# A change to a kernel

A Trainium2 kernel in Tile for eight cores. Each change is traced through the code before it is run; then its result is given, and at the end why.

## The inputs

From the reference program:

~~~python
D_MODEL = 2048
BATCH = 1
SEQ = 256
DEPTH = 2
CHUNK = 64
N_MIXERS = 2
HEAD_DIM = 64
N_HEADS = D_MODEL // HEAD_DIM
N_KV_HEADS = N_HEADS // 8
GROUP = N_HEADS // N_KV_HEADS
WINDOW = 128
WINDOW_CHUNKS = WINDOW // CHUNK
QKV_DIM = (N_HEADS + 2 * N_KV_HEADS) * HEAD_DIM
ROPE_THETA = 10000.0
LRU_WIDTH = D_MODEL
GATE_BLOCKS = 8
GATE_BLOCK_W = LRU_WIDTH // GATE_BLOCKS
CONV_WIDTH = 4
LRU_C = 8.0
D_FF = 4 * D_MODEL
NORM_EPS = 1e-6
NEG_INF = -1e30
kernel_name = "hybrid_swa_sink_rglru_sqrelu_trunk"
_drawn_inputs = setup_float32
def setup_float32(seed: int = 0) -> dict:
    key = jax.random.key(0)
    ks = iter(jax.random.split(key, 32))
    n_a = (DEPTH + N_MIXERS - 1) // N_MIXERS
    n_b = DEPTH // N_MIXERS
    f32 = jnp.float32
    def nrm(shape, fan_in):
        return jax.random.normal(next(ks), shape, f32) * (fan_in ** -0.5)
    def small(shape, s=0.01):
        return jax.random.normal(next(ks), shape, f32) * s
    x = jax.random.normal(next(ks), (BATCH, SEQ, D_MODEL), f32)
    mix_norm = 1.0 + small((DEPTH, D_MODEL), 0.05)
    mlp_norm = 1.0 + small((DEPTH, D_MODEL), 0.05)
    final_norm = 1.0 + small((D_MODEL,), 0.05)
    a_w_qkv = nrm((n_a, D_MODEL, QKV_DIM), D_MODEL)
    a_b_qkv = small((n_a, QKV_DIM))
    a_sinks = jax.random.normal(next(ks), (n_a, N_HEADS), f32) * 0.5
    a_w_o = nrm((n_a, N_HEADS * HEAD_DIM, D_MODEL), N_HEADS * HEAD_DIM)
    a_b_o = small((n_a, D_MODEL))
    b_w_in = nrm((n_b, D_MODEL, 2 * LRU_WIDTH), D_MODEL)
    b_b_in = small((n_b, 2 * LRU_WIDTH))
    b_conv_w = nrm((n_b, CONV_WIDTH, LRU_WIDTH), CONV_WIDTH)
    b_conv_b = small((n_b, LRU_WIDTH))
    b_gate_a_w = nrm((n_b, GATE_BLOCKS, GATE_BLOCK_W, GATE_BLOCK_W), GATE_BLOCK_W)
    b_gate_a_b = small((n_b, LRU_WIDTH))
    b_gate_x_w = nrm((n_b, GATE_BLOCKS, GATE_BLOCK_W, GATE_BLOCK_W), GATE_BLOCK_W)
    b_gate_x_b = small((n_b, LRU_WIDTH))
    u = jax.random.uniform(next(ks), (n_b, LRU_WIDTH), f32, 0.9, 0.999)
    base = u ** (1.0 / LRU_C)
    b_lambda = jnp.log(base) - jnp.log1p(-base)
    b_w_out = nrm((n_b, LRU_WIDTH, D_MODEL), LRU_WIDTH)
    b_b_out = small((n_b, D_MODEL))
    mlp_w_up = nrm((DEPTH, D_MODEL, D_FF), D_MODEL)
    mlp_w_down = nrm((DEPTH, D_FF, D_MODEL), D_FF)
    return {"x": x, "mix_norm": mix_norm, "mlp_norm": mlp_norm, "final_norm": final_norm,
            "a_w_qkv": a_w_qkv, "a_b_qkv": a_b_qkv, "a_sinks": a_sinks, "a_w_o": a_w_o, "a_b_o": a_b_o,
            "b_w_in": b_w_in, "b_b_in": b_b_in, "b_conv_w": b_conv_w, "b_conv_b": b_conv_b,
            "b_gate_a_w": b_gate_a_w, "b_gate_a_b": b_gate_a_b, "b_gate_x_w": b_gate_x_w,
            "b_gate_x_b": b_gate_x_b, "b_lambda": b_lambda, "b_w_out": b_w_out, "b_b_out": b_b_out,
            "mlp_w_up": mlp_w_up, "mlp_w_down": mlp_w_down}
def setup_float32(seed=0):
    import zlib
    import numpy as np
    out = dict(_drawn_inputs(seed))
    spreads = {}
    factors = {'a_b_qkv': 3.539,
     'a_sinks': 8.0,
     'a_b_o': 3.611,
     'b_b_in': 3.978,
     'b_conv_b': 3.937,
     'b_gate_a_b': 64.0,
     'b_gate_x_b': 29.208,
     'b_b_out': 8.0}
    for name, (base, spread) in spreads.items():
        noise = np.random.default_rng([zlib.crc32(name.encode()), seed]).standard_normal(out[name].shape)
        drawn = base * np.exp(spread * noise) if base else spread * noise
        out[name] = __import__('jax').numpy.asarray(drawn.astype(out[name].dtype))
    for name, factor in factors.items():
        out[name] = (out[name] * factor).astype(out[name].dtype)
    return out
def setup_inputs():
    return {k: jnp.asarray(v).astype(jnp.bfloat16) for k, v in setup_float32(0).items()}
~~~

## The kernel

This version passes the check below. Parts that the changes do not touch are left out, as marked.

~~~python
import numpy as np
import ml_dtypes
import concourse.bass as bass
import concourse.tile as tile
from concourse import mybir
BF = mybir.dt.bfloat16
F32 = mybir.dt.float32
ALU = mybir.AluOpType
ACT = mybir.ActivationFunctionType
AX = mybir.AxisListType
D = 2048
KT = D // 128
T = 128
DIMS8 = ("core_a", "core_b", "hbm")
def input_shard_spec():
    return {
# ... lines 17 to 23 left out
        "b_gate_a_b": (None, DIMS8),
        "b_gate_x_w": (None, DIMS8, None, None),
        "b_gate_x_b": (None, DIMS8),
        "b_lambda": (None, DIMS8),
        "b_w_out": (None, None, DIMS8),
        "b_b_out": (None, DIMS8),
# ... lines 30 to 32 left out
def _rope_tables():
    half = 32
    freqs = 10000.0 ** (-np.arange(half, dtype=np.float32) / half)
    ang = np.arange(256, dtype=np.float32)[:, None] * freqs[None, :].astype(np.float32)
    c, s = np.cos(ang), np.sin(ang)
    return np.concatenate([c, c, -s, s], axis=1).astype(np.float32)
def kernel(tc: tile.TileContext, ins: dict, outs: list) -> None:
    nc = tc.nc
    out = outs[0]
    groups = [list(range(8))]
    pe, dve, act, pool = nc.tensor, nc.vector, nc.scalar, nc.gpsimd
# ... lines 44 to 49 stand in the diff
        tc.sbuf_pool(name="tmp", bufs=1) as tp,
        tc.psum_pool(name="psm", bufs=5) as pm,
        tc.psum_pool(name="pss", bufs=3) as psm,
# ... lines 53 to 62 stand in the diff
            if depth and len(chain) >= depth:
                tc.add_manual_dep(d.ins, chain[-depth].ins.name,
                                  mybir.DependencyInfo(mybir.DependencyClass.Sync, mybir.DependencyReason.DATA),
                                  reason="limits the loads in flight")
            chain.append(d)
            return d
        xt = [sb.tile([128, D], BF, name=f"x{t}", tag=f"y{t}") for t in range(2)]
        x = ins["x"]
        g0row = sb.tile([16, 128], BF, name="g0row")
        ident = sb.tile([128, 128], BF, name="ident")
        identf = sb.tile([128, 128], F32, name="identf")
        wqkv = wp.tile([128, KT, 384], BF, name="wqkv", tag="wA")
        wqv = ins["a_w_qkv"][0].rearrange("(k p) c -> p k c", p=128)
        bqkv = sb.tile([128, 384], BF, name="bqkv")
        bq = ins["a_b_qkv"]
# ... lines 78 to 84 stand in the diff
        mask = sb.tile([128, 1024], BF, name="mask")
        pool.memset(mask[:], 0.0)
        pool.memset(mask[0:1, 0:64], 1.0)
        pool.memset(mask[32:33, 64:128], 1.0)
        pool.memset(mask[0:1, 128:640].rearrange("p (h k) -> p h k", h=4)[:, :, 64:128], -1e30)
# ... lines 90 to 92 left out
        ones_bf = sb.tile([128, 1], BF, name="ones_bf")
        pool.memset(ones_bf[:], 1.0)
        ones_f = sb.tile([128, 128], F32, name="ones_f")
        pool.memset(ones_f[:], 1.0)
        epsb = sb.tile([128, 1], F32, name="epsb")
        pool.memset(epsb[:], 1e-6)
        kz = [sb.tile([128, 2, 128], BF, name=f"kz{t}") for t in range(2)]
        vz = [sb.tile([128, 2, 128], BF, name=f"vz{t}") for t in range(2)]
        vhi = sb.tile([64, 2, 128], BF, name="vhi")
        for z in (*kz, *vz, vhi):
            pool.memset(z[:], 0.0)
        act.dma_start(out=ident[:], in_=ident_dram[:, :])
        act.dma_start(out=g0row[:], in_=ins["mix_norm"][0, :].rearrange("(k p) -> k p", p=128))
# ... lines 106 to 111 left out
        nc.sync.dma_start(out=bqkv[:, 0:256], in_=bq[0:1, bass.ds(pid_sp * 256, 256)].broadcast_to([128, 256]))
        nc.sync.dma_start(out=bqkv[:, 256:320], in_=bq[0:1, bass.ds((pid_sp // 2) * 64 + 2048, 64)].broadcast_to([128, 64]))
        nc.sync.dma_start(out=bqkv[:, 320:384], in_=bq[0:1, bass.ds((pid_sp // 2) * 64 + 2304, 64)].broadcast_to([128, 64]))
        nc.sync.dma_start(out=rope2[:], in_=rope_dram[:, :].rearrange("(t p) c -> p t c", p=128))
        nc.sync.dma_start(out=xt[1][:], in_=x[0, 128:256, :])
        pool.dma_start(out=sink[:], in_=ins["a_sinks"][0:1, :].broadcast_to([128, 4]))
        wo = wp.tile([128, KT, 256], BF, name="wo")
        wov = ins["a_w_o"][0].rearrange("(k p) c -> p k c", p=128)
        for i in range(2):
            wload(wo[:, 8 * i:8 * i + 8, :], wov[:, 8 * i:8 * i + 8, :])
        def prow_load(r, ap, n=2):
            pool.dma_start(out=prow[r:r + n, :], in_=ap)
        def rows(ap):
            return ap.rearrange("(j p) -> j p", p=128)
        pool.dma_start(out=xs2[:], in_=x[0, :, bass.ds(pid_gp * 256, 256)].rearrange("(t p) c -> p t c", p=128))
        prow_load(0, ins["mix_norm"][1, bass.ds(pid_gp * 256, 256)].rearrange("(j p) -> j p", p=128))
        prow_load(2, ins["mlp_norm"].rearrange("l (j p) -> (l j) p", p=128), 4)
        prow_load(6, rows(ins["a_b_o"][0, :]))
        prow_load(8, ins["b_b_in"][0, bass.ds(pid_gp * 256, 256)].rearrange("(j p) -> j p", p=128))
# ... lines 131 to 140 stand in the diff
            for i in range(8):
                b, q = i // 4, i % 4
                w = wp.tile([128, 4, 512], BF, name=f"up{l}_{i}", tag=f"up{i}")
                wload(w[:], v[:, 4 * q:4 * q + 4, 512 * b:512 * b + 512], depth)
                ts.append(w)
            return ts
        def load_dn(l, depth):
            ts = []
            v = ins["mlp_w_down"][l].rearrange("(m p) c -> p m c", p=128)
            for c in range(4):
                w = wp.tile([128, 8, 512], BF, name=f"dn{l}_{c}", tag=f"dn{c}")
                for i in range(2):
                    wload(w[:, 4 * i:4 * i + 4, :], v[:, 4 * i:4 * i + 4, 512 * c:512 * c + 512], depth)
                ts.append(w)
            return ts
        up = [None, None]
        dn = [None, None]
        up[0] = load_up(0, 2)
        nc.sync.dma_start(out=identf[:], in_=identf_dram[:, :])
        dn[0] = load_dn(0, 2)
        win = wp.tile([128, KT, 512], BF, name="win", tag="wA")
        wiv = ins["b_w_in"][0].rearrange("(k p) c -> p k c", p=128)
        for i in range(2):
            for c in range(2):
                wload(win[:, 8 * i:8 * i + 8, 256 * c:256 * c + 256],
                      wiv[:, 8 * i:8 * i + 8, bass.ds(pid_sp * 256 + 2048 * c, 256)], 2)
        gaw = wp.tile([128, 2, 256], BF, name="gaw")
# ... lines 168 to 178 stand in the diff
        pg = psm.tile([128, 16], BF, name="pg", tag="s")
        pe.transpose(pg[:], g0row[:], ident[0:16, 0:16])
        g0 = sb.tile([128, 16], F32, name="g0")
        dve.tensor_copy(g0[:], pg[:])
        def mmt(name):
            return pm.tile([128, 512], F32, name=name, tag="m")
        with tc.collective(replica_groups=groups, shared_outs=shared, sems=32) as cc:
            sem_i = [0]
            def send(dst, src, pattern, kind):
                s = cc.sems[sem_i[0]]
                sem_i[0] += 1
# ... lines 190 to 198 stand in the diff
                junk = tp.tile([128, D], BF, name="junk", tag="junk", bufs=1)
                ssq = tp.tile([128, 1], F32, name="ssq0", tag="ssq0")
                act.activation(junk[:], xt[t][:], ACT.Square, accum_out=ssq[:])
                lnv = tp.tile([128, 1], F32, name="lnv", tag="lnv")
                act.activation(lnv[:], ssq[:], ACT.Ln, scale=1.0 / D, bias=epsb[:])
                s1 = tp.tile([128, 1], F32, name="s1", tag="s1", bufs=2)
                act.activation(s1[:], lnv[:], ACT.Exp, scale=-0.5)
                qst[t] = s1
            def qkv_trans(t, b):
                pt = psm.tile([128, 8, 128], BF, name="pt", tag="s")
                for i in range(8):
                    k = b * 8 + i
                    pe.transpose(pt[:, i, :], xt[t][:, k * 128:(k + 1) * 128], ident[:])
                dve.tensor_tensor(xgT[t][:, 8 * b:8 * b + 8, :], pt[:],
                                  g0[:, 8 * b:8 * b + 8].unsqueeze(2).broadcast_to([128, 8, 128]), ALU.mult)
            def warm(n):
                pw = mmt("warm")
                for i in range(n):
                    pe.matmul(pw[:], mask[:, 0:128], mask[:, 128:640], start=(i == 0), stop=(i == n - 1))
            def qkv_mm(t):
                s1 = qst[t]
                pq = mmt("pq")
                for k in range(KT):
                    pe.matmul(pq[:, 0:384], xgT[t][:, k, :], wqkv[:, k, :], start=(k == 0), stop=(k == KT - 1))
                qk = tp.tile([128, 384], F32, name="qk", tag="sg")
                dve.scalar_tensor_tensor(qk[:], pq[:, 0:384], s1[:], bqkv[:], ALU.mult, ALU.add)
                v5 = qk[:, 0:320].rearrange("p (h two d) -> p h two d", h=5, two=2)
                ta = tp.tile([128, 5, 2, 32], F32, name="ta", tag="pr")
                tb = tp.tile([128, 5, 2, 32], F32, name="tb", tag="eg")
                cosb = rope[t][:, 0:64].unsqueeze(1).broadcast_to([128, 5, 64])
# ... lines 229 to 252 left out
            def attn_scores(t):
                qT = qst[t]
                m4 = tp.tile([128, 4], F32, name="m4", tag="m4")
                sc = []
                if t == 0:
                    ps = mmt("ps0")
# ... lines 259 to 262 left out
                    sc = [ps[:, h * 128:(h + 1) * 128] for h in range(4)]
                    W = 128
                else:
                    W = 192
                    for g in range(2):
                        ps = mmt(f"ps1{g}")
                        pe.matmul(ps[:, 0:384], mask[:, 0:128], mask[:, 640:1024], start=True, stop=False)
                        ps2 = ps[:, 0:384].rearrange("p (i k) -> p i k", i=2)
                        pe.matmul(ps2[:, :, 0:64], qT[:, g, :], kz[0][:, :, 64:128], start=False, stop=False)
                        pe.matmul(ps2[:, :, 64:192], qT[:, g, :], kz[1][:], start=False, stop=True)
                        dve.tensor_reduce(m4[:, 2 * g:2 * g + 2], ps[:, 0:384].rearrange("p (h k) -> p h k", h=2), AX.X, ALU.max)
                        sc += [ps[:, i * 192:(i + 1) * 192] for i in range(2)]
                mx = tp.tile([128, 4], F32, name="mx", tag="mx")
                dve.scalar_tensor_tensor(mx[:], m4[:], 0.125, sink[:], ALU.mult, ALU.max)
                nm = tp.tile([128, 4], F32, name="nm", tag="nm")
                dve.tensor_scalar(nm[:], mx[:], -1.0, None, ALU.mult)
                sd = tp.tile([128, 4], F32, name="sd", tag="sd")
                dve.tensor_tensor(sd[:], sink[:], mx[:], ALU.subtract)
                att[t] = (sc, nm, sd, W)
            def attn_exp(t):
                sc, nm, sd, W = att[t]
                es = tp.tile([128, 4], F32, name="es", tag="es")
                P = tp.tile([128, 4, W], F32, name="P", tag="junk", bufs=1)
                sm = tp.tile([128, 4], F32, name="sm", tag="sm")
                for h in range(4):
                    act.activation(P[:, h, :], sc[h], ACT.Exp, scale=0.125, bias=nm[:, h:h + 1], accum_out=sm[:, h:h + 1])
                act.activation(es[:], sd[:], ACT.Exp)
                den = tp.tile([128, 4], F32, name="den", tag="den")
                dve.tensor_tensor(den[:], sm[:], es[:], ALU.add)
                rd = tp.tile([128, 4], F32, name="rd", tag="rd")
                dve.reciprocal(rd[:], den[:])
                Pb = tp.tile([128, 4, W], BF, name="Pb", tag="Pb", bufs=2)
                dve.tensor_tensor(Pb[:], P[:], rd[:].unsqueeze(2).broadcast_to([128, 4, W]), ALU.mult)
                att[t] = Pb
            def attn_pv(t):
# ... lines 298 to 310 stand in the diff
                    act.activation(PT0[:], pt0[:], ACT.Copy)
                po = psm.tile([128, 2, 128], F32, name="po", tag="s")
                for j in range(2):
                    if t == 1:
                        for i in range(2):
                            pe.matmul(po[:, j, :], vhi[:, i, :], PT0[:, 2 * j + i, :], start=(i == 0), stop=False)
                    for i in range(2):
                        pe.matmul(po[:, j, :], vz[t][:, i, :], PT1[:, 2 * j + i, :], start=(t == 0 and i == 0), stop=(i == 1))
                ao = tp.tile([128, 256], BF, name="ao", tag="ao", bufs=2)
# ... lines 320 to 326 stand in the diff
                dve.tensor_copy(cols[:], pp[:])
                for t in range(2):
                    px = psm.tile([128, 2, T], BF, name="px", tag="s")
                    for j in range(2):
                        pe.transpose(px[:, j, :], xs[t][:, j * 128:(j + 1) * 128], ident[:])
                    for j in range(2):
                        dve.tensor_scalar(xb[t][:, j, :], px[:, j, :], cols[:, 6 + j:7 + j], None, ALU.add)
            h = [[sb.tile([128, 2, T], F32, name=f"h{i}_{t}") for t in range(2)] for i in range(2)]
            def ssq_send(i, t, ht):
                sq = tp.tile([128, 2, T], BF, name="sq", tag="sq", bufs=2)
                act.activation(sq[:], ht[:], ACT.Square)
                pq = psm.tile([128, 1], F32, name="pssq", tag="s")
                for j in range(2):
                    pe.matmul(pq[:], sq[:, j, :], ones_bf[:], start=(j == 0), stop=(j == 1))
                act.activation(ssq_src[i][t][:], pq[:], ACT.Copy)
                gather_small(ssq_dst[i][t], ssq_src[i][t])
            def gather_small(dst, src):
                send(dst[:].unsqueeze(2), src[:], "R p f -> S p R f", "repeat")
            def ms_col(i, t):
                tot = tp.tile([128, 1], F32, name="tot", tag="tot")
                dve.tensor_reduce(tot[:], ssq_dst[i][t][:], AX.X, ALU.add)
                ms = tp.tile([128, 1], F32, name="ms", tag="ms")
                dve.tensor_scalar(ms[:], tot[:], 1.0 / D, 1e-6, ALU.mult, ALU.add)
                return ms
            def rsqrt_col(i, t):
                ms = ms_col(i, t)
                ln = tp.tile([128, 1], F32, name="lnr", tag="lnr")
                act.activation(ln[:], ms[:], ACT.Ln)
                s = tp.tile([128, 1], F32, name="sr", tag="sr")
                act.activation(s[:], ln[:], ACT.Exp, scale=-0.5)
                return s
            def bcast_row(col, name):
                dg = tp.tile([128, 128], F32, name="dg", tag="dg")
                dve.tensor_scalar(dg[:], identf[:], col[:], None, ALU.mult)
                pb = psm.tile([128, 128], F32, name="pb", tag="s")
                pe.matmul(pb[:], ones_f[:], dg[:], start=True, stop=True)
                b = tp.tile([128, 128], F32, name=name, tag=name)
                act.activation(b[:], pb[:], ACT.Copy)
# ... lines 365 to 371 stand in the diff
                ht = hout
                dve.tensor_tensor(ht[:], po[:], resid[:], ALU.add)
                hg = tp.tile([128, 256], BF, name="hg", tag="hg", bufs=2)
                for j in range(2):
                    dve.tensor_scalar(hg[:, j * 128:(j + 1) * 128], ht[:, j, :], cols[:, gc + j:gc + j + 1], None, ALU.mult)
                gather(Fb[1][t], hg)
                ssq_send(i_ssq, t, ht)
            hids = {}
            def up_evac(ps, l, t, b):
                if b == 0:
                    hids[l, t] = sb.tile([128, 8, T], BF, name=f"hid{l}_{t}", tag=f"hid{t}")
                r = tp.tile([128, 512], F32, name="relu", tag="relu", bufs=2)
                act.activation(r[:], ps[:], ACT.Relu)
                dve.tensor_tensor(hids[l, t][:, 4 * b:4 * b + 4, :], ps[:].rearrange("p (m f) -> p m f", m=4),
# ... lines 386 to 410 stand in the diff
                    pe.matmul(ps[:].rearrange("p a b -> p (a b)"), ident[:], Fb[0][t][:, r, :], start=(r == 0), stop=(r == 7))
                tm = tp.tile([128, 2, T], F32, name="tm", tag="tm")
                dve.tensor_tensor(tm[:], ps[:], s2b[:].unsqueeze(1).broadcast_to([128, 2, T]), ALU.mult)
                dve.tensor_tensor(hnew[:], tm[:], hprev[:], ALU.add)
            def mlp_scale(i, t):
                ms = ms_col(i, t)
                s2 = tp.tile([128, 1], F32, name="s2", tag="s2")
                dve.reciprocal(s2[:], ms[:])
                return bcast_row(s2, f"s2b{t}")
# ... lines 420 to 429 stand in the diff
                dve.tensor_tensor(ab[:], lam, nl[:], ALU.min)
                e = tp.tile([128, 2], F32, name="el", tag="el")
                act.activation(e[:], ab[:], ACT.Exp)
                l1 = tp.tile([128, 2], F32, name="l1", tag="l1")
                act.activation(l1[:], e[:], ACT.Ln, bias=1.0)
                mxl = tp.tile([128, 2], F32, name="mxl", tag="mxl")
                dve.tensor_scalar(mxl[:], nl[:], 0.0, None, ALU.max)
# ... lines 437 to 465 stand in the diff
                    act.activation(xcb[:, j, :], xc[:, j, :], ACT.Copy)
# ... lines 467 to 478 stand in the diff
                act.activation(y2[:], yc[:], ACT.Square)
                dve.scalar_tensor_tensor(y2[:], y2[:], 1.0 / 0.044715, yc[:], ALU.add, ALU.mult)
                e = tp.tile([128, 2, T], F32, name="eg2", tag="eg2")
                act.activation(e[:], y2[:], ACT.Exp, scale=-1.5957691216057308 * 0.044715)
                act.activation(e[:], e[:], ACT.Ln, bias=1.0)
                act.activation(e[:], e[:], ACT.Exp, scale=-1.0)
                dve.tensor_tensor(yb[:], yb[:], e[:], ALU.mult)
# ... lines 486 to 518 stand in the diff
                    init = 0.0 if t == 0 else hs[j][:, T - 1:T]
                    dve.tensor_tensor_scan(hs[j][:, t * T:(t + 1) * T], a[:, j, :], u[:, j, :], init, ALU.mult, ALU.add)
                    dve.tensor_tensor(ho[:, j * T:(j + 1) * T], hs[j][:, t * T:(t + 1) * T], yb[:, j, :], ALU.mult)
                gather(Fb[0][t], ho)
            def send_h2(t):
                hg = tp.tile([128, 256], BF, name="hg2", tag="hg", bufs=2)
                for j in range(2):
                    dve.tensor_scalar(hg[:, j * 128:(j + 1) * 128], h[1][t][:, j, :], cols[:, j:j + 1], None, ALU.mult)
# ... lines 527 to 547 stand in the diff
                qkv_trans(0, 0)
                qkv_trans(0, 1)
                warm(14)
                qkv_mm(0)
# ... lines 552 to 559 left out
                qkv_mm(1)
                proj_stage(0, wo, Fb[0][0], xb[0], 2, h[0][0], 0)
                qkv_heads(1)
                attn_scores(1)
# ... lines 564 to 611 stand in the diff
~~~

## The check

Each version is built for the chip and then run in the instruction-level simulator with its race detector on. The run must end, and the outputs must be finite and agree with the reference within bounds. A version can fail by a data race, a semaphore race, a deadlock, NaN or inf, wrong values, a read of memory that it has not written, or a refusal by the build. The simulator fills memory that was never written with NaN and refuses most reads of bytes that still belong to an earlier tile. Tile gives a tile its slot at its first write; tiles of one tag take their slots in the order in which the code first writes them, while other ready work may be reordered; a deadlock over slots is found when the kernel is built.

## Change 1, to the kernel above

~~~diff
--- before.py
+++ after.py
@@ -44,6 +44,10 @@
     rope_dram = nc.inline_tensor(_rope_tables(), name="rope_tab")
     ident_dram = nc.inline_tensor(np.eye(128).astype(ml_dtypes.bfloat16), name="ident_bf")
     identf_dram = nc.inline_tensor(np.eye(128).astype(np.float32), name="ident_f")
+    bk = np.zeros((2, 256), np.float32)
+    bk[0, 0:128] = 1.0
+    bk[1, 128:256] = 1.0
+    blk_dram = nc.inline_tensor(bk.astype(ml_dtypes.bfloat16), name="blk_ones")
     with (
         tc.sbuf_pool(name="wp", bufs=1) as wp,
         tc.sbuf_pool(name="sb", bufs=1) as sb,
@@ -53,10 +57,11 @@
     ):
         pid_sp = nc.sync.partition_id()
         pid_gp = nc.gpsimd.partition_id()
-        Fb = [[sb.tile([128, 8, 256], BF, name=f"F{i}_{t}") for t in range(2)] for i in range(2)]
+        Ff = [[sb.tile([128, 2080], BF, name=f"F{i}_{t}") for t in range(2)] for i in range(2)]
+        Fb = [[Ff[i][t][:, 0:2048].rearrange("p (r f) -> p r f", r=8) for t in range(2)] for i in range(2)]
         ssq_src = [[sb.tile([128, 1], F32, name=f"qs{i}_{t}") for t in range(2)] for i in range(4)]
         ssq_dst = [[sb.tile([128, 8], F32, name=f"qd{i}_{t}") for t in range(2)] for i in range(4)]
-        shared = [f[:] for fl in Fb for f in fl] + [q[:] for ql in ssq_dst for q in ql]
+        shared = [f[:] for fl in Ff for f in fl] + [q[:] for ql in ssq_dst for q in ql]
         chain = []
         def wload(out_ap, in_ap, depth=3):
             d = nc.sync.dma_start(out=out_ap, in_=in_ap)
@@ -78,7 +83,7 @@
         rope2 = sb.tile([128, 2, 128], F32, name="rope2")
         rope = [rope2[:, t, :] for t in range(2)]
         sink = sb.tile([128, 4], BF, name="sink")
-        NR = 30
+        NR = 26
         prow = sb.tile([NR, 128], BF, name="prow")
         xs2 = sb.tile([128, 2, 256], BF, name="xs2")
         xs = [xs2[:, t, :] for t in range(2)]
@@ -131,10 +136,13 @@
         prow_load(10, ins["b_b_in"][0, bass.ds(pid_gp * 256 + 2048, 256)].rearrange("(j p) -> j p", p=128))
         prow_load(12, ins["b_conv_w"][0].rearrange("w (j p) -> (w j) p", p=128), 8)
         prow_load(20, rows(ins["b_conv_b"][0, :]))
-        prow_load(22, rows(ins["b_gate_a_b"][0, :]))
-        prow_load(24, rows(ins["b_gate_x_b"][0, :]))
-        prow_load(26, rows(ins["b_lambda"][0, :]))
-        prow_load(28, rows(ins["b_b_out"][0, :]))
+        grow = sb.tile([2, 2, 128], BF, name="grow")
+        blk = sb.tile([2, 256], BF, name="blk")
+        pool.dma_start(out=grow[:, 0, :], in_=rows(ins["b_gate_a_b"][0, :]))
+        pool.dma_start(out=grow[:, 1, :], in_=rows(ins["b_gate_x_b"][0, :]))
+        pool.dma_start(out=blk[:], in_=blk_dram[:, :])
+        prow_load(22, rows(ins["b_lambda"][0, :]))
+        prow_load(24, rows(ins["b_b_out"][0, :]))
         def load_up(l, depth):
             ts = []
             v = ins["mlp_w_up"][l].rearrange("(k p) c -> p k c", p=128)
@@ -168,11 +176,11 @@
         gxw = wp.tile([128, 2, 256], BF, name="gxw")
         wload(gaw[:], ins["b_gate_a_w"][0, 0].rearrange("(k p) c -> p k c", p=128), 2)
         wload(gxw[:], ins["b_gate_x_w"][0, 0].rearrange("(k p) c -> p k c", p=128), 2)
-        up[1] = load_up(1, 2)
         wout = wp.tile([128, KT, 256], BF, name="wout")
         wtv = ins["b_w_out"][0].rearrange("(k p) c -> p k c", p=128)
         for i in range(2):
             wload(wout[:, 8 * i:8 * i + 8, :], wtv[:, 8 * i:8 * i + 8, :], 2)
+        up[1] = load_up(1, 2)
         dn[1] = load_dn(1, 2)
         fg = sb.tile([128, D], BF, name="fg")
         wload(fg[:], ins["final_norm"][:].unsqueeze(0).broadcast_to([128, D]), 2)
@@ -190,9 +198,9 @@
                 inc = cc.remote_dma_broadcast_einops(dst, src, remote_sem=s, **{kind: pattern})
                 cc.wait_inc(s, inc, acquire=[dst])
             def gather(dst, src):
-                send(dst[:], src[:], "R p f -> S p R f", "repeat")
+                send(dst, src[:], "R p f -> S p R f", "repeat")
             def alltoall(dst, src):
-                send(dst[:], src[:], "R p S f -> S p R f", "rearrange")
+                send(dst, src, "R p S f -> S p R f", "rearrange")
             xgT = [sb.tile([128, KT, T], BF, name=f"xgT{t}", tag=f"xg{t}") for t in range(2)]
             qst = {}
             def qkv_stats(t):
@@ -298,13 +306,13 @@
                 Pb = att[t]
                 W = 128 if t == 0 else 192
                 o = W - 128
-                PT1 = tp.tile([128, 4, 128], BF, name="PT1", tag="PT1")
+                PT1 = tp.tile([128, 4, 128], BF, name="PT1", tag="yc")
                 pt = psm.tile([128, 4, 128], BF, name="ptp", tag="s")
                 for h in range(4):
                     pe.transpose(pt[:, h, :], Pb[:, h, o:o + 128], ident[:])
                 dve.tensor_copy(PT1[:], pt[:])
                 if t == 1:
-                    PT0 = tp.tile([64, 4, 128], BF, name="PT0", tag="PT0", bufs=1)
+                    PT0 = tp.tile([64, 4, 128], BF, name="PT0", tag="tm", bufs=1)
                     pt0 = psm.tile([64, 4, 128], BF, name="ptp0", tag="s")
                     for h in range(4):
                         pe.transpose(pt0[:, h, :], Pb[:, h, 0:64], ident[:])
@@ -320,7 +328,7 @@
                 dve.tensor_copy(ao[:], po[:].rearrange("p a b -> p (a b)"))
                 gather(Fb[0][t], ao)
             cols = sb.tile([128, NR], F32, name="cols")
-            xb = [sb.tile([128, 2, T], F32, name=f"xb{t}") for t in range(2)]
+            xb = [sb.tile([128, 2, T], F32, name=f"xb{t}", tag=f"xb{t}") for t in range(2)]
             def setup_cols():
                 pp = psm.tile([128, NR], BF, name="pp", tag="s")
                 pe.transpose(pp[:], prow[:], ident[0:NR, 0:NR])
@@ -365,7 +373,7 @@
                 return b
             def proj_stage(t, w, src, resid, gc, hout, i_ssq):
                 po = psm.tile([128, 2, T], F32, name="pproj", tag="s")
-                sv = src[:].rearrange("p r (j f) -> p (r j) f", j=2)
+                sv = src.rearrange("p r (j f) -> p (r j) f", j=2)
                 for j in range(2):
                     for k in range(KT):
                         pe.matmul(po[:, j, :], w[:, k, j * 128:(j + 1) * 128], sv[:, k, :], start=(k == 0), stop=(k == KT - 1))
@@ -386,25 +394,91 @@
                                   r[:].rearrange("p (m f) -> p m f", m=4), ALU.mult)
             def up_half(l, t, b):
                 ps = mmt("upx")
-                sv = Fb[1][t][:].rearrange("p r (j f) -> p (r j) f", j=2)
+                sv = Fb[1][t].rearrange("p r (j f) -> p (r j) f", j=2)
                 for k in range(KT):
                     for m in range(4):
                         pe.matmul(ps[:, m * 128:(m + 1) * 128], up[l][4 * b + k // 4][:, k % 4, m * 128:(m + 1) * 128], sv[:, k, :],
                                   start=(k == 0 and m == 0), stop=(k == KT - 1 and m == 3))
                 up_evac(ps, l, t, b)
             ys = {}
-            def down(l, t, c):
+            def down(l, t, c, mid=None):
                 if c == 0:
                     ys[l, t] = sb.tile([128, 8, 256], BF, name=f"y{l}_{t}", tag=f"y{t}")
                 y, hid = ys[l, t], hids[l, t]
                 ps = mmt("dn")
                 for i in range(4):
+                    if i == 2 and mid is not None:
+                        mid()
                     for m in range(8):
                         pe.matmul(ps[:, i * 128:(i + 1) * 128], dn[l][c][:, m, i * 128:(i + 1) * 128], hid[:, m, :],
                                   start=(m == 0), stop=(m == 7))
                 act.activation(y[:, 2 * c:2 * c + 2, :].rearrange("p a b -> p (a b)"), ps[:], ACT.Copy)
                 if c == 3:
-                    alltoall(Fb[0][t], y)
+                    alltoall(Fb[0][t], y[:])
+            def down_tok(t, q, p):
+                l = 1
+                if p == 0 and q == 0:
+                    ys[l, t] = sb.tile([128, 2, 8, 128], BF, name=f"yt{t}", tag=f"y{t}")
+                y, hid = ys[l, t][:, q, :, :], hids[l, t]
+                ps = mmt("dn")
+                for i in range(2):
+                    for m in range(8):
+                        w = dn[l][2 * p + i][:, m, :].rearrange("p (s f) -> p s f", s=2)[:, :, 128 * q:128 * q + 128]
+                        pe.matmul(ps[:, i * 256:(i + 1) * 256].rearrange("p (s f) -> p s f", s=2), hid[:, m, :], w,
+                                  start=(m == 0), stop=(m == 7))
+                act.activation(y[:, 4 * p:4 * p + 4, :].rearrange("p a b -> p (a b)"), ps[:], ACT.Copy)
+                if p == 1:
+                    alltoall(Ff[0][t][:, 1024 * q:1024 * q + 1024].rearrange("p (r f) -> p r f", r=8), y)
+            htok = {}
+            def htok_stage(t):
+                pt = psm.tile([128, 2, 128], F32, name="pht", tag="s")
+                for j in range(2):
+                    pe.transpose(pt[:, j, :], h[0][t][:, j, :], identf[:])
+                htok[t] = sb.tile([128, 2, 128], F32, name=f"htok{t}", tag=f"xb{t}")
+                act.activation(htok[t][:], pt[:], ACT.Copy)
+            def mlp_scale_col(i, t):
+                ms = ms_col(i, t)
+                s2 = tp.tile([128, 1], F32, name="s2c", tag=f"s2c{t}")
+                dve.reciprocal(s2[:], ms[:])
+                return s2
+            mf = {}
+            def fin_sum(t, q, s2):
+                ps = psm.tile([128, 128], F32, name="ysum", tag="s")
+                pv = Ff[0][t][:, 1024 * q:1024 * q + 1024].rearrange("p (r f) -> p r f", r=8)
+                for r in range(8):
+                    pe.matmul(ps[:], ident[:], pv[:, r, :], start=(r == 0), stop=(r == 7))
+                hn = tp.tile([128, 128], F32, name="hn", tag="hn", bufs=2)
+                dve.scalar_tensor_tensor(hn[:], ps[:], s2[:], htok[t][:, q, :], ALU.mult, ALU.add)
+                hb = tp.tile([128, 130], BF, name="hb", tag="hb", bufs=2)
+                sq = tp.tile([128, 128], F32, name="sqf", tag="sqf")
+                act.activation(sq[:], hn[:], ACT.Square, accum_out=hb[:, 128:130].bitcast(F32))
+                dve.tensor_copy(hb[:, 0:128], hn[:])
+                dst = Ff[1][t][:, 1040 * q:1040 * q + 1040].rearrange("p (r f) -> p r f", r=8)
+                gather(dst, hb)
+            def fin_mul(t, q):
+                if not mf:
+                    mf[0] = wp.tile([128, 2, 2, 8, 128], F32, name="mf", tag="wA")
+                dst = Ff[1][t][:, 1040 * q:1040 * q + 1040].rearrange("p (r f) -> p r f", r=8)
+                dve.tensor_tensor(mf[0][:, t, q, :, :], dst[:, :, 0:128],
+                                  fg[:].rearrange("p (r q f) -> p r q f", r=8, q=2)[:, :, q, :], ALU.mult)
+            def fin_out(t):
+                tot = tp.tile([128, 1], F32, name="totf", tag="totf")
+                sv = Ff[1][t][:].bitcast(F32).rearrange("p (n f) -> p n f", n=16)[:, :, 64]
+                dve.tensor_reduce(tot[:], sv, AX.X, ALU.add)
+                ln = tp.tile([128, 1], F32, name="lnf", tag="lnf")
+                act.activation(ln[:], tot[:], ACT.Ln, scale=1.0 / D, bias=epsb[:])
+                sc = tp.tile([128, 1], F32, name="scf", tag="scf")
+                act.activation(sc[:], ln[:], ACT.Exp, scale=-0.5)
+                ot = sb.tile([128, 8, 2, 128], BF, name=f"ot{t}", tag=f"xg{t}")
+                for b in range(2):
+                    src = mf[0][:, t, :, 4 * b:4 * b + 4, :].rearrange("p q r f -> p r q f")
+                    dst = ot[:, 4 * b:4 * b + 4, :, :]
+                    if b == 0:
+                        dve.tensor_scalar(dst, src, sc[:], None, ALU.mult)
+                    else:
+                        act.activation(dst, src, ACT.Copy, scale=sc[:])
+                    nc.sync.dma_start(out=out[0, t * 128:(t + 1) * 128, b * 1024:(b + 1) * 1024],
+                                      in_=dst.rearrange("p r q f -> p (r q f)"))
             def reduce_stage(t, s2b, hprev, hnew):
                 ps = psm.tile([128, 2, T], F32, name="ysum", tag="s")
                 for r in range(8):
@@ -420,10 +494,20 @@
             xc_in = [sb.tile([128, 3 + 256], F32, name=f"xc{j}") for j in range(2)]
             hs = [sb.tile([128, 256], F32, name=f"hs{j}") for j in range(2)]
             clam = sb.tile([128, 2], F32, name="clam")
+            clam2 = sb.tile([128, 2], F32, name="clam2")
+            cbx = sb.tile([128, 2], F32, name="cbx")
+            zero = sb.tile([128, 4], F32, name="zero")
+            pool.memset(zero[:], 0.0)
             def rg_setup():
                 for j in range(2):
-                    pool.memset(xc_in[j][:, 0:3], 0.0)
-                lam = cols[:, 26:28]
+                    dve.tensor_scalar(xc_in[j][:, 0:3], zero[:, 0:3], cols[:, 10 + j:11 + j], None, ALU.subtract)
+                sw = tp.tile([128, 2], F32, name="sw", tag="sw")
+                dve.tensor_tensor(sw[:], cols[:, 12:14], cols[:, 14:16], ALU.add)
+                for w in range(2, 4):
+                    dve.tensor_tensor(sw[:], sw[:], cols[:, 12 + 2 * w:14 + 2 * w], ALU.add)
+                dve.tensor_tensor(sw[:], sw[:], cols[:, 10:12], ALU.mult)
+                dve.tensor_tensor(cbx[:], sw[:], cols[:, 20:22], ALU.add)
+                lam = cols[:, 22:24]
                 nl = tp.tile([128, 2], F32, name="nl", tag="nl")
                 dve.tensor_scalar(nl[:], lam, -1.0, None, ALU.mult)
                 ab = tp.tile([128, 2], F32, name="ab", tag="ab")
@@ -437,29 +521,27 @@
                 sp = tp.tile([128, 2], F32, name="sp", tag="sp")
                 dve.tensor_tensor(sp[:], mxl[:], l1[:], ALU.add)
                 dve.tensor_scalar(clam[:], sp[:], -8.0, None, ALU.mult)
+                dve.tensor_scalar(clam2[:], sp[:], -16.0, None, ALU.mult)
             rg = {}
             tiny = sb.tile([128, 1], F32, name="tiny")
             pool.memset(tiny[:], 1e-18)
-            def win_mm(t, c0):
-                sv = Fb[1][t][:].rearrange("p r (j f) -> p (r j) f", j=2)
+            def win_mm(t, c):
+                sv = Fb[1][t].rearrange("p r (j f) -> p (r j) f", j=2)
                 ps = mmt("win")
-                for c in range(2):
-                    for k in range(KT):
-                        pe.matmul(ps[:, c * 128:(c + 1) * 128], win[:, k, (c0 + c) * 128:(c0 + c + 1) * 128], sv[:, k, :],
-                                  start=(k == 0), stop=(k == KT - 1))
-                return ps[:, 0:256].rearrange("p (c f) -> p c f", c=2)
+                for k in range(KT):
+                    pe.matmul(ps[:, 0:128], win[:, k, c * 128:(c + 1) * 128], sv[:, k, :], start=(k == 0), stop=(k == KT - 1))
+                return ps[:, 0:128]
             def rg_x(t):
-                sbr = bcast_row(rsqrt_col(1, t), f"sb{t}")
-                ps = win_mm(t, 2)
-                pr = tp.tile([128, 2, T], F32, name="prx", tag="pr")
-                dve.tensor_tensor(pr[:], ps, sbr[:].unsqueeze(1).broadcast_to([128, 2, T]), ALU.mult)
                 o = 3 + t * T
                 xc = tp.tile([128, 2, T], F32, name="xcv", tag="xcv", bufs=2)
                 xcb = tp.tile([128, 2, T], BF, name="xcb", tag="xcb")
-                for j in range(2):
-                    act.activation(xc_in[j][:, o:o + T], pr[:, j, :], ACT.Identity, bias=cols[:, 10 + j:11 + j])
-                for j in range(2):
-                    dve.tensor_scalar(xc[:, j, :], xc_in[j][:, o - 3:o - 3 + T], cols[:, 12 + j:13 + j], cols[:, 20 + j:21 + j], ALU.mult, ALU.add)
+                sbr = None
+                for j in range(2):
+                    ps = win_mm(t, 2 + j)
+                    if j == 0:
+                        sbr = bcast_row(rsqrt_col(1, t), f"sb{t}")
+                    dve.tensor_tensor(xc_in[j][:, o:o + T], ps, sbr[:], ALU.mult)
+                    dve.tensor_scalar(xc[:, j, :], xc_in[j][:, o - 3:o - 3 + T], cols[:, 12 + j:13 + j], cbx[:, j:j + 1], ALU.mult, ALU.add)
                     for w in range(1, 4):
                         dve.scalar_tensor_tensor(xc[:, j, :], xc_in[j][:, o - 3 + w:o - 3 + w + T], cols[:, 12 + 2 * w + j:13 + 2 * w + j],
                                                  xc[:, j, :], ALU.mult, ALU.add)
@@ -467,12 +549,11 @@
                 rg[t] = (sbr, xc, xcb)
             def rg_y(t):
                 sbr, xc, xcb = rg[t]
-                ps = win_mm(t, 0)
-                pr = tp.tile([128, 2, T], F32, name="pry", tag="pry")
-                dve.tensor_tensor(pr[:], ps, sbr[:].unsqueeze(1).broadcast_to([128, 2, T]), ALU.mult)
                 yb = tp.tile([128, 2, T], F32, name="yb", tag="yb", bufs=2)
                 for j in range(2):
-                    dve.tensor_scalar(yb[:, j, :], pr[:, j, :], cols[:, 8 + j:9 + j], None, ALU.add)
+                    ps = win_mm(t, j)
+                    dve.tensor_tensor(yb[:, j, :], ps, sbr[:], ALU.mult)
+                    dve.tensor_scalar(yb[:, j, :], yb[:, j, :], cols[:, 8 + j:9 + j], None, ALU.add)
                 yc = tp.tile([128, 2, T], F32, name="yc", tag="yc")
                 dve.tensor_scalar(yc[:], yb[:], -10.0, 10.0, ALU.max, ALU.min)
                 y2 = tp.tile([128, 2, T], F32, name="y2", tag="y2")
@@ -486,33 +567,36 @@
                 rg[t] = (xc, xcb, yb)
             def rg_rest(t):
                 xc, xcb, yb = rg[t]
-                pg = mmt("gates")
+                pgs = []
                 for g, w in enumerate((gaw, gxw)):
+                    pg = mmt("gates")
+                    pe.matmul(pg[:, 0:256], grow[:, g, :], blk[:], start=True, stop=False)
                     for e in range(2):
-                        c = 2 * g + e
                         for k in range(2):
-                            pe.matmul(pg[:, c * 128:(c + 1) * 128], w[:, k, e * 128:(e + 1) * 128], xcb[:, k, :], start=(k == 0), stop=(k == 1))
-                eg = tp.tile([128, 4, T], F32, name="eg", tag="eg")
-                for c in range(4):
-                    dve.tensor_scalar(eg[:, c, :], pg[:, c * 128:(c + 1) * 128], cols[:, 22 + c:23 + c], -80.0, ALU.add, ALU.max)
-                sg = tp.tile([128, 4, T], F32, name="sg", tag="sg")
+                            pe.matmul(pg[:, e * 128:(e + 1) * 128], w[:, k, e * 128:(e + 1) * 128], xcb[:, k, :],
+                                      start=False, stop=(e == 1 and k == 1))
+                    pgs.append(pg)
+                def sigmoid(g):
+                    z = tp.tile([128, 2, T], F32, name=f"sg{g}", tag=f"sg{g}")
+                    dve.tensor_scalar(z[:], pgs[g][:, 0:256].rearrange("p (e f) -> p e f", e=2), -80.0, None, ALU.max)
+                    act.activation(z[:], z[:], ACT.Exp, scale=-1.0)
+                    act.activation(z[:], z[:], ACT.Ln, bias=1.0)
+                    act.activation(z[:], z[:], ACT.Exp, scale=-1.0)
+                    return z
+                r = sigmoid(0)
+                a2 = tp.tile([128, 2, T], F32, name="a2", tag="a2")
                 a = tp.tile([128, 2, T], F32, name="av", tag="av")
-                for g in range(2):
-                    q = slice(2 * g, 2 * g + 2)
-                    act.activation(sg[:, q, :], eg[:, q, :], ACT.Exp, scale=-1.0)
-                    act.activation(sg[:, q, :], sg[:, q, :], ACT.Ln, bias=1.0)
-                    act.activation(sg[:, q, :], sg[:, q, :], ACT.Exp, scale=-1.0)
-                    if g == 0:
-                        for j in range(2):
-                            act.activation(a[:, j, :], sg[:, j, :], ACT.Exp, scale=clam[:, j:j + 1])
-                a2 = tp.tile([128, 2, T], F32, name="a2", tag="a2")
-                dve.tensor_tensor(a2[:], a[:], a[:], ALU.mult)
+                for j in range(2):
+                    act.activation(a2[:, j, :], r[:, j, :], ACT.Exp, scale=clam2[:, j:j + 1])
                 dve.tensor_scalar(a2[:], a2[:], -1.0, 1.0, ALU.mult, ALU.add)
+                ig = sigmoid(1)
                 mu = tp.tile([128, 2, T], F32, name="mu", tag="mu")
                 act.activation(mu[:], a2[:], ACT.Ln, bias=tiny[:])
                 act.activation(mu[:], mu[:], ACT.Exp, scale=0.5)
+                for j in range(2):
+                    act.activation(a[:, j, :], r[:, j, :], ACT.Exp, scale=clam[:, j:j + 1])
+                dve.tensor_tensor(xc[:], ig[:], xc[:], ALU.mult)
                 u = tp.tile([128, 2, T], F32, name="u", tag="u")
-                dve.tensor_tensor(xc[:], sg[:, 2:4, :], xc[:], ALU.mult)
                 dve.tensor_tensor(u[:], mu[:], xc[:], ALU.mult)
                 ho = tp.tile([128, 256], BF, name="ho", tag="ao", bufs=2)
                 for j in range(2):
@@ -527,21 +611,7 @@
                 gather(Fb[1][t], hg)
                 ssq_send(1, t, h[1][t])
                 for j in range(2):
-                    dve.tensor_scalar(h[1][t][:, j, :], h[1][t][:, j, :], cols[:, 28 + j:29 + j], None, ALU.add)
-            def final_stage(t):
-                hb = tp.tile([128, 256], BF, name="hb", tag="hg", bufs=2)
-                act.activation(hb[:], h[1][t][:].rearrange("p a b -> p (a b)"), ACT.Copy)
-                gather(Fb[1][t], hb)
-                ssq_send(3, t, h[1][t])
-                s = rsqrt_col(3, t)
-                ot = sb.tile([128, D], BF, name=f"ot{t}", tag=f"xg{t}")
-                sv = Fb[1][t][:].rearrange("p r (j f) -> p (r j) f", j=2)
-                for b in range(2):
-                    pt = psm.tile([128, 1024], BF, name="ptf", tag="s")
-                    for i in range(8):
-                        pe.transpose(pt[:, i * 128:(i + 1) * 128], sv[:, 8 * b + i, :], ident[:])
-                    dve.scalar_tensor_tensor(ot[:, b * 1024:(b + 1) * 1024], pt[:], s[:], fg[:, b * 1024:(b + 1) * 1024], ALU.mult, ALU.mult)
-                    nc.sync.dma_start(out=out[0, t * 128:(t + 1) * 128, b * 1024:(b + 1) * 1024], in_=ot[:, b * 1024:(b + 1) * 1024])
+                    dve.tensor_scalar(h[1][t][:, j, :], h[1][t][:, j, :], cols[:, 24 + j:25 + j], None, ALU.add)
             ET = mybir.EngineType
             with tc.manual_schedule(engines={ET.PE, ET.Pool, ET.DVE, ET.Activation}):
                 qkv_stats(0)
@@ -564,48 +634,55 @@
                 attn_exp(1)
             with tc.manual_schedule(engines={ET.PE, ET.Pool}):
                 warm(4)
+                up_half(0, 0, 0)
                 attn_pv(1)
                 rg_setup()
-                up_half(0, 0, 0)
+                up_half(0, 0, 1)
                 proj_stage(1, wo, Fb[0][1], xb[1], 2, h[0][1], 0)
-                up_half(0, 0, 1)
-                up_half(0, 1, 0)
                 for c in range(4):
                     down(0, 0, c)
                 s20 = mlp_scale(0, 0)
-                up_half(0, 1, 1)
+                up_half(0, 1, 0)
                 reduce_stage(0, s20, h[0][0], h[1][0])
                 send_h2(0)
-                down(0, 1, 0)
-                down(0, 1, 1)
+                up_half(0, 1, 1)
                 rg_x(0)
                 rg_y(0)
+                down(0, 1, 0, lambda: rg_rest(0))
+                down(0, 1, 1)
                 down(0, 1, 2)
+                s21 = mlp_scale(0, 1)
                 down(0, 1, 3)
-                s21 = mlp_scale(0, 1)
-                rg_rest(0)
+                proj_stage(0, wout, Fb[0][0], h[1][0], 4, h[0][0], 2)
                 reduce_stage(1, s21, h[0][1], h[1][1])
                 send_h2(1)
-                proj_stage(0, wout, Fb[0][0], h[1][0], 4, h[0][0], 2)
+                htok_stage(0)
+                up_half(1, 0, 0)
                 rg_x(1)
                 rg_y(1)
-                up_half(1, 0, 0)
+                up_half(1, 0, 1)
+                down_tok(0, 0, 0)
                 rg_rest(1)
-                up_half(1, 0, 1)
-                down(1, 0, 0)
-                down(1, 0, 1)
+                down_tok(0, 0, 1)
+                down_tok(0, 1, 0)
+                down_tok(0, 1, 1)
                 proj_stage(1, wout, Fb[0][1], h[1][1], 4, h[0][1], 2)
-                down(1, 0, 2)
-                down(1, 0, 3)
-                s20 = mlp_scale(2, 0)
+                s20 = mlp_scale_col(2, 0)
+                fin_sum(0, 0, s20)
+                htok_stage(1)
                 up_half(1, 1, 0)
-                reduce_stage(0, s20, h[0][0], h[1][0])
+                fin_sum(0, 1, s20)
+                s21 = mlp_scale_col(2, 1)
                 up_half(1, 1, 1)
-                s21 = mlp_scale(2, 1)
-                down(1, 1, 0)
-                final_stage(0)
-                down(1, 1, 1)
-                down(1, 1, 2)
-                down(1, 1, 3)
-                reduce_stage(1, s21, h[0][1], h[1][1])
-                final_stage(1)
+                fin_mul(0, 0)
+                fin_mul(0, 1)
+                fin_out(0)
+                down_tok(1, 0, 0)
+                down_tok(1, 0, 1)
+                down_tok(1, 1, 0)
+                fin_sum(1, 0, s21)
+                down_tok(1, 1, 1)
+                fin_mul(1, 0)
+                fin_sum(1, 1, s21)
+                fin_mul(1, 1)
+                fin_out(1)
~~~

### Trace

1. Hunks in order.
- 44: adds `blk_dram` [2,256].
- 53: `Ff` [128,2080] replaces the F tiles; `Fb` becomes a view of columns 0:2048; `shared` lists `Ff`.
- 78/131: `NR` 30→26; gate biases move to `grow`; lambda goes to rows 22–23, b_out to 24–25.
- 168: `wout` loads before `up[1]`.
- 190/365/386: APs are passed instead of tiles.
- 298/320: `PT1` takes tag `yc`, `PT0` tag `tm`, `xb` a named tag.
- 386: `down` gets `mid`; new `down_tok`, `htok_stage`, `fin_*`.
- 420–486: conv bias folded into `cbx`; `win_mm` per column block; gates in two PSUM tiles.
- 527: `final_stage` removed.
- 564: schedule reordered.

2. Bias rows. Loads fill rows 0–1, 2–5, 6–7, 8–9, 10–11, 12–19, 20–21, 22–23, 24–25, which is all 26. `pe.transpose(pp[:], prow[:], ident[0:NR, 0:NR])` gives [128,26], an even count. The readers agree: `lam = cols[:, 22:24]` and `cols[:, 24 + j:25 + j]`. No stale 26 or 28 index is left in the printed code.

3. Gate bias matmul. `pe.matmul(pg[:, 0:256], grow[:, g, :], blk[:], start=True, stop=False)` has K=2, M=128, N=256. Column e*128+f receives grow[e,g,m], because blk row e is one only in block e. Could the later matmuls erase it? They all carry `start=False`, and the first set the written bits of columns 0:256, so all four add. The Trainium skill says in its PSUM page that a matmul without `first_mm` adds where the bit is set. The bias is therefore kept, and each gate tile has its own bank.

4. Conv fold. `xc_in` now holds x without bx, and its first three columns hold 0 − bx. The conv gives Σw·xr + cb + bx·Σw. With xr = −bx in padding, that tap contributes w(−bx+bx) = 0. `sw` sums cols 12:14, 14:16, then w=2 → 16:18 and w=3 → 18:20. For t=0, o=3, tap 0 reads columns 0:128; for t=1, o=131, it reads 128:256, written at t=0 as 3:131 and at t=1 from 131. Every column has a writer. `zero` is filled by `pool.memset(zero[:], 0.0)` and is tracked.

5. `win_mm`: x uses blocks 2,3 and y uses 0,1, matching the load at `256 * c`. `sbr` is made at j=0 after the matmul and before its first use. `clam2` = −16·sp gives a² directly, the value `a*a` had.

6. `down(0, 1, 0, lambda: rg_rest(0))`. `ps` holds finished groups i=0,1 when two `gates` tiles open: three of five `m` slots. Do the gates need anything later on PE? They are read by DVE max, with inputs from `xcb` of `rg_x(0)`, which is earlier. After the `mid` call, i=2 starts a new group in `ps`; clearing bits leaves the earlier columns' data. No cycle.

7. `down_tok`. Arguments are (t,q,p). For i, `dn[l][2p+i]` holds columns 512(2p+i) on; split s=2, f=256, slice 128q. The output column block 2i+s lands at y index 4p+2i+s, whose owner is core 2(2p+i)+s: equal. First trip p=0,q=0 creates the tile; p=1 writes 4:8 and sends. Each group is eight matmuls; i=0 closes before i=1 clears. The output is 2×256 fp32, one bank. lhsT is hidden by token, so y is token-major. The tile is 4096 B, as `y{t}`.

8. `fin_sum`. The sum over eight r gives [token,128]. `htok[t][:, q, :]` is the transpose of `h[0][t]` block q, written after `proj_stage(t, wout, ...)`. The fp32 transpose has fp32 output and `identf`. `s2` is per token, the right partition axis now. One PSUM input, one SBUF tensor: legal. `hb` is 260 B per row; the float at elements 128:130 sits at byte 256, a multiple of 4. ACT writes it and DVE writes 0:128, disjoint.

9. `Ff[1][t]` in the tail: q=0 covers 0:1040, q=1 covers 1040:2080, so every element is received. The bitcast gives 1040 floats = 16×65, and index 64 is the sum of squares. Sixteen values cover 2048 features. Does a gather overwrite live data? `Ff[1][0]` was last read by `up_half(1, 0, 1)`, earlier on PE; `Ff[1][1]` by `up_half(1, 1, 1)`, before `fin_sum(1, 0, s21)`. `Ff[0][t]` is read by `proj_stage(t, wout, ...)`: for t=0 before `down_tok(0,...)`, for t=1 before `down_tok(1,...)`. The cross-core hold comes from `acquire=[dst]`, whose inner workings are not printed.

10. Semaphores. Sends: ao 2, proj 8, down layer 0 2, h2 4, ho 2, down_tok 4, fin_sum 4 = 26, under `sems=32`, each used once.

11. Does an unused `ssq_dst[3]`, still in `shared`, matter? No printed line reads or writes it now. The Trainium skill does not say how a listed but unwritten output is treated; it stays an unresolved risk, as no read of it exists.

12. Tags. `mf` is 2·2·8·128·4 = 16384 B, equal to `win`, whose last read is in `rg_y(1)`. `htok` 1024 B = `xb`, last read in the wo projections. `PT1` and `yc` are 1024 B each, and `PT0` and `tm` likewise; both attention uses precede. `ot` 4096 B = `xgT`. Freed tags (`pry`, `PT0`, `PT1`, smaller `eg` and `sg`) nearly offset the new tiles; growth is about 1.4 KB.

13. Load queue. `up[1]` waits on `up_half(0,1,1)`, `dn[1]` on `down(0,1,3)`; `wout` is in front and waits for no slot. `proj_stage(0, wout)` thus cannot be stuck behind them. `fg` and `mf` follow naturally.

14. Output. `mf` order (t,q,r,f) is permuted to (r,q,f), the feature order 256r+128q+f that `fg` also uses. `act.activation(dst, src, ACT.Copy, scale=sc[:])` has a per-partition scale, which the Trainium skill says ACTIVATE accepts as a pointer.

15. Weighing: no printed line yields a fault. The riskiest new access is the gather into `Ff[1][t]` over live hidden-input data; `up_half(1, t, 1)` precedes `fin_sum(t, 0, ...)` and `acquire=[dst]` covers the region. The residual risk is builder treatment of the unused shared tile and of partial views. The version is expected to pass.

Verdict before the run: it passes the check (chance of passing: 81 in 100).

### Result

The version produced NaN or inf.

~~~text
concourse.bass_interp.WorkerFailure: Worker process crashed during simulation: 1 (exit code 1), 6 (exit code 1), 7 (exit code 1), 8 (exit code 1)
Worker 1 raised bass_rust.NonfiniteError: hb_1947 has 1 nan elements, 0.006009615384615385%
(The other workers' errors are in this exception's `raised`, and on stderr.)
~~~

## Trying a fix

One NaN in `hb_1947` at 0.006009615384615385% means one of 16640 = 128 x 130 elements, the whole bf16 tile `hb` that `gather(dst, hb)` sends. The other workers' errors are not shown. `act.activation(sq[:], hn[:], ACT.Square, accum_out=hb[:, 128:130].bitcast(F32))` puts an fp32 sum into two bf16 columns. Column 128 is its low half: arbitrary mantissa bits, which read as bf16 are NaN when bits 7 to 14 are all ones and the rest are not zero, about one value in 256. With 128 rows a send, a hit is likely though the sum is finite. One repair is to send numbers that are valid bf16 and keep precision: a rounded sum plus its rounding remainder. This keeps one gather of 130 columns. The bitcast in `fin_out` must change with it; no other printed line packs fp32 this way.

~~~diff
--- before.py
+++ after.py
@@ -452,5 +452,8 @@
                 hb = tp.tile([128, 130], BF, name="hb", tag="hb", bufs=2)
                 sq = tp.tile([128, 128], F32, name="sqf", tag="sqf")
-                act.activation(sq[:], hn[:], ACT.Square, accum_out=hb[:, 128:130].bitcast(F32))
+                sf = tp.tile([128, 1], F32, name="ssqf", tag="ssq0")
+                act.activation(sq[:], hn[:], ACT.Square, accum_out=sf[:])
+                dve.tensor_copy(hb[:, 128:129], sf[:])
+                dve.tensor_tensor(hb[:, 129:130], sf[:], hb[:, 128:129], ALU.subtract)
                 dve.tensor_copy(hb[:, 0:128], hn[:])
                 dst = Ff[1][t][:, 1040 * q:1040 * q + 1040].rearrange("p (r f) -> p r f", r=8)
@@ -464,6 +467,8 @@
             def fin_out(t):
                 tot = tp.tile([128, 1], F32, name="totf", tag="totf")
-                sv = Ff[1][t][:].bitcast(F32).rearrange("p (n f) -> p n f", n=16)[:, :, 64]
-                dve.tensor_reduce(tot[:], sv, AX.X, ALU.add)
+                sv = Ff[1][t][:].rearrange("p (n f) -> p n f", n=16)[:, :, 128:130]
+                part = tp.tile([128, 16], F32, name="partf", tag="dg")
+                dve.tensor_reduce(part[:], sv, AX.X, ALU.add)
+                dve.tensor_reduce(tot[:], part[:], AX.X, ALU.add)
                 ln = tp.tile([128, 1], F32, name="lnf", tag="lnf")
                 act.activation(ln[:], tot[:], ACT.Ln, scale=1.0 / D, bias=epsb[:])
~~~

Both sent columns become ordinary finite bf16 values, and their sum keeps about 16 bits of the square sum, ample for the norm. The payload stays 130 columns, so the 2080-column layout and the send count hold. `ssq0` and `dg` are existing tags whose earlier users come first and are no smaller, so space does not grow. The remaining risk is a fault in the tail that the stopped run never reached, such as the permuted output or a value bound. Chance of passing: 83 in 100.

The patched version passed the check.

The run confirms that two ordinary bf16 columns are accepted and accurate enough; the patched version was not run on a chip. The patch cures the fault and adds no ordering between cores. It gives up the exact fp32 sum and adds small vector operations.

"the rest are not zero" is too wide: bits 0 to 6 must not all be zero, since the sign alone gives an infinity. "a hit is likely" overstates one send: about 0.5 NaN are expected over 128 rows.

## Why change 1 failed

The deciding rule comes from the message: its element count shows that finiteness was judged over `hb` as BF, not over the fp32 view through which the sum was written. Which access raised it is not named; likely the send, which reads all 130 columns as BF.

Before the change `final_stage` kept the two kinds apart: `hb` held bf16 values alone, and `ssq_send(3, t, h[1][t])` sent the sum from an F32 tile into an F32 tile.

On a chip only the checker objects: the Trainium skill's DMA page makes a plain DMA a memory copy, casting only between different dtypes, and `fin_out` restores the float with `bitcast(F32)` while `fin_mul` reads only `dst[:, :, 0:128]`.

The trace in hindsight. Step 8 went wrong. It wrote "`hb` is 260 B per row; the float at elements 128:130 sits at byte 256, a multiple of 4" and closed on alignment and on ACT and DVE writing disjoint columns. It assumed that bytes written as fp32 remain harmless when the same tile is read as BF. The question to ask was what the low half can look like as bf16. The check lists NaN or inf as a failure of its own beside wrong values, and the message shows that this reaches an intermediate tile such as `hb`.

Step 9 met the receiving side, "The bitcast gives 1040 floats", and again tested only the indices. Step 15 then wrote "no printed line yields a fault", which was false, and put the main risk on overwriting `Ff[1][t]`, which the results do not bear out.

Steps 9 and 15 also gave a wrong reason for that overwrite being safe. `acquire=[dst]` makes this core's later reads and writes of `dst` wait for the count; it holds back no peer's push. The order follows from the data instead: a peer's `fin_sum(t, ...)` sums blocks from all eight cores, and each core sends its block only after its own `up_half(1, t, ...)` has read `Ff[1][t]`. Step 9 gave the same reason for `Ff[0][t]`. There too the data give the order: `down_tok(t, ...)` needs `Ff[1][t]` blocks from all eight cores, and each core gathers its block only after its own `proj_stage(t, wout, ...)` has read `Ff[0][t]`.

The count of 26 sends in step 10 stands. Step 11's unused `ssq_dst[3]` was named a risk, not a fault; the patched version still lists it in `shared` and passed.

To carry over. When a change packs an fp32 value into a bf16 tile through a bitcast, check every later access that sees those bytes as bf16: the low half can be a NaN or infinity pattern and stop a simulator that checks the values as bf16.
